# A change to a kernel

A Trainium2 kernel in Tile for eight cores. Each change is traced through the code before it is run; then its result is given, and at the end why.

## The inputs

From the reference program:

~~~python
D_MODEL = 1024
BATCH = 1
SEQ = 256
DEPTH = 2
CTX_LEN = 256
GRID_W = 64
EPS = 1e-6
CONV_W = D_MODEL // 4
CONV_K = 31
MLSTM_DH = 64
MLSTM_W = D_MODEL // 4
MLSTM_HEADS = MLSTM_W // MLSTM_DH
MLSTM_CHUNK = 64
DIFF_DH = 64
DIFF_DV = 2 * DIFF_DH
DIFF_W = D_MODEL // 2
DIFF_HEADS = DIFF_W // DIFF_DV
MIX_W = CONV_W + MLSTM_W + DIFF_W
Q_BLOCK = 128
ROPE_BASE = 10000.0
AXIS_ROT = DIFF_DH // 2
IN_SIZES = (2 * CONV_W, MLSTM_W, MLSTM_W, MLSTM_W, MLSTM_W, 4 * MLSTM_HEADS, 2 * DIFF_HEADS * DIFF_DH, 2 * DIFF_HEADS * DIFF_DH, DIFF_W)
IN_W = sum(IN_SIZES)
PEER_HEADS = 8
PEER_DK = 128
N_KEYS = 128
N_EXPERTS = N_KEYS * N_KEYS
PEER_TOPK = 16
TOKEN_BLOCK = 128
kernel_name = "hybrid_conv_mlstm_diffattn_peer_block"
_drawn_inputs = setup_float32
def setup_float32(seed: int = 0) -> dict:
    key = jax.random.key(0)
    ks = jax.random.split(key, 24)
    f32 = jnp.float32
    def nrm(k, shape, scale):
        return jax.random.normal(k, shape, f32) * scale
    gate_offset = jnp.array([0.0, 3.0, 0.0, 3.0], f32)[None, :, None]
    return {
        "x": nrm(ks[0], (BATCH, SEQ, D_MODEL), 1.0),
        "c": nrm(ks[1], (BATCH, D_MODEL), 1.0),
        "ctx": nrm(ks[2], (BATCH, CTX_LEN, D_MODEL), 1.0),
        "c_ctx": nrm(ks[3], (D_MODEL,), 1.0),
        "ada_w": nrm(ks[4], (DEPTH, D_MODEL, 6 * D_MODEL), 0.5 * D_MODEL ** -0.5),
        "ada_b": nrm(ks[5], (DEPTH, 6 * D_MODEL), 0.02),
        "norm1_g": 1.0 + nrm(ks[6], (DEPTH, D_MODEL), 0.02),
        "norm2_g": 1.0 + nrm(ks[7], (DEPTH, D_MODEL), 0.02),
        "w_in": nrm(ks[8], (DEPTH, D_MODEL, IN_W), D_MODEL ** -0.5),
        "conv_w": nrm(ks[9], (DEPTH, CONV_K, 1, CONV_W), CONV_K ** -0.5),
        "conv_b": nrm(ks[10], (DEPTH, CONV_W), 0.02),
        "conv_ln_g": 1.0 + nrm(ks[11], (DEPTH, CONV_W), 0.02),
        "conv_ln_b": nrm(ks[12], (DEPTH, CONV_W), 0.02),
        "mlstm_gate_b": gate_offset + nrm(ks[13], (DEPTH, 4, MLSTM_HEADS), 0.5),
        "mlstm_norm_g": 1.0 + nrm(ks[14], (DEPTH, MLSTM_DH), 0.02),
        "diff_lambda": nrm(ks[15], (DEPTH, 4, DIFF_DH), 0.1),
        "diff_norm_g": 1.0 + nrm(ks[16], (DEPTH, DIFF_DV), 0.02),
        "w_out": nrm(ks[17], (DEPTH, MIX_W, D_MODEL), MIX_W ** -0.5),
        "peer_wq": nrm(ks[18], (DEPTH, D_MODEL, PEER_HEADS * PEER_DK), D_MODEL ** -0.5),
        "peer_keys": nrm(ks[19], (DEPTH, PEER_HEADS, 2, N_KEYS, PEER_DK // 2), (PEER_DK // 2) ** -0.5),
        "peer_u": nrm(ks[20], (DEPTH, N_EXPERTS, D_MODEL), D_MODEL ** -0.5),
        "peer_v": nrm(ks[21], (DEPTH, N_EXPERTS, D_MODEL), PEER_HEADS ** -0.5),
        "final_g": 1.0 + nrm(ks[22], (D_MODEL,), 0.02),
    }
def setup_float32(seed=0):
    import zlib
    import numpy as np
    out = dict(_drawn_inputs(seed))
    spreads = {}
    factors = {'norm1_g': 5.138,
     'norm2_g': 4.378,
     'conv_b': 7.519,
     'conv_ln_g': 8.0,
     'conv_ln_b': 8.0,
     'mlstm_norm_g': 8.0,
     'diff_lambda': 8.0,
     'diff_norm_g': 7.298,
     'final_g': 2.828}
    for name, (base, spread) in spreads.items():
        noise = np.random.default_rng([zlib.crc32(name.encode()), seed]).standard_normal(out[name].shape)
        drawn = base * np.exp(spread * noise) if base else spread * noise
        out[name] = jnp.asarray(drawn.astype(out[name].dtype))
    for name, factor in factors.items():
        out[name] = (out[name] * factor).astype(out[name].dtype)
    return out
def setup_inputs():
    return {k: jnp.asarray(v).astype(jnp.bfloat16) for k, v in setup_float32(0).items()}
~~~

## The kernel

This version passes the check below. Parts that the changes do not touch are left out, as marked.

~~~python
import math
import numpy as np
import ml_dtypes
from concourse import mybir
import concourse.bass as bass
from concourse.kernels.custom_comms.mesh import (
    tile_mesh_allgather_device,
    tile_mesh_alltoall_device,
)
A = mybir.AluOpType
AF = mybir.ActivationFunctionType
AX = mybir.AxisListType
f32 = mybir.dt.float32
bf = mybir.dt.bfloat16
f16 = mybir.dt.float16
i32 = mybir.dt.int32
# ... lines 17 to 31 left out
def host_consts():
    c = {}
    fl = np.zeros((8, 128, 40), np.float32)
    em = np.zeros((8, 128, 128), np.float32)
    mk = np.zeros((8, 128, 2, 256), np.float32)
    p = np.arange(128)
    for r in range(8):
# ... lines 39 to 48 left out
        em[r] = (p[:, None] % 32 == p[None, :] % 32) * (p[None, :] // 32 == r % 4)
        for j in range(2):
            src = 128 * j + p[:, None]
# ... lines 52 to 83 left out
def bc(ap, shape):
    return ap.to_broadcast(shape)
# ... lines 86 to 88 left out
def _kernel(tc, ins, outs):
    nc = tc.nc
    V, S, T, G = nc.vector, nc.scalar, nc.tensor, nc.gpsimd
    hc = host_consts()
    con = {k: nc.inline_tensor(v, name="cst_" + k) for k, v in hc.items()}
    ld = nc.sync.dma_start
    with tc.sbuf_pool(name="cp", bufs=1) as C, tc.sbuf_pool(name="wp", bufs=1) as W, \
            tc.sbuf_pool(name="fp", bufs=12) as F, tc.sbuf_pool(name="mp", bufs=4) as M, \
            tc.psum_pool(name="pp", bufs=8) as PS:
        def ps(dt=f32, w=512):
            return PS.tile([128, w], dt, name="ps", tag="ps", bufs=6)
        def pu(dt=f32, w=512):
            return PS.tile([128, w], dt, name="pu", tag="pu", bufs=2)
        def fr(dt=f32, w=512):
            return F.tile([128, w], dt, name="fr", tag="fr")
        def sm(w, dt=f32):
            nb = w * (4 if dt in (f32, i32) else 2)
            return M.tile([128, w], dt, name="sm%d" % nb, tag="sm%d" % nb)
        def wt(shape, dt, name, tag, bufs=None):
            return W.tile(shape, dt, name=name, tag=tag, **({"bufs": bufs} if bufs else {}))
        opened = []
        def begin(dsts):
            cm = tc.collective(replica_groups=RG, shared_outs=dsts, sems=len(dsts))
            opened.append((cm, cm.__enter__(), dsts))
# ... lines 113 to 124 left out
        def mod_begin(l):
            modT[l] = C.tile([128, 48, 2], f32, name="modT%d" % l)
            begin([modT[l][:].rearrange("p (r c) v -> p r (c v)", r=8)])
# ... lines 128 to 143 left out
        ld(out=xin[0:32, :], in_=ins["ctx"][0, :, :])
        ld(out=xin[32:64, :], in_=ins["x"][0, :, :])
# ... lines 146 to 151 left out
        eps = C.tile([128, 1], f32, name="eps")
# ... lines 153 to 155 left out
        onesb = C.tile([128, 128], bf, name="onesb")
# ... lines 157 to 159 left out
        RO = {}
# ... lines 161 to 167 left out
        G.dma_start(out=abr[:], in_=ins["ada_b"][:, :].rearrange("l (k p) -> (l k) p", p=128))
# ... lines 169 to 174 left out
        G.dma_start(out=rows[64:66, 0:32], in_=ins["conv_b"][:, :])
        RO["cb"] = 64
        G.dma_start(out=rows[96:98, 0:64], in_=ins["mlstm_norm_g"][:, :])
# ... lines 178 to 181 left out
        def load_win(l):
            w = wt([128, 8, NWC], bf, "win", "win")
            wi = ins["w_in"]
            def part(c0, start, n, reps=1, step=0):
                if reps == 1:
                    src = wi[l, :, bass.ds(start, n) if not isinstance(start, int) else slice(start, start + n)]
                    ld(out=w[:, :, c0:c0 + n], in_=src.rearrange("(k p) c -> p k c", p=128))
                else:
                    src = wi[l, :, bass.ds(start, reps * step)].rearrange("(k p) (z c) -> p k z c", p=128, z=reps)
# ... lines 191 to 203 left out
        win_rest = load_win(0)
        wifs = [None, None]
        def make_wif(l):
            tg = fr()
            tv = tg[:, 0:256].rearrange("p (k q c) -> p k q c", q=2, c=16)
            for q in range(2):
                V.tensor_tensor(tv[:, :, q], wins[l][:, :, 544:560],
                                bc(fl[:, 6 + 16 * q:22 + 16 * q].unsqueeze(1), [128, 8, 16]), A.mult)
            ws = sm(16)
            V.tensor_reduce(ws[:].rearrange("p (k q) -> p k q", q=2), tv, AX.X, A.add)
            wif = wt([128, 8, 128], bf, "wif", "wif")
            G.tensor_copy(wif[:].rearrange("p k (q c) -> p k q c", q=2),
                          bc(ws[:].rearrange("p (k q) -> p k q", q=2).unsqueeze(3), [128, 8, 2, 64]))
            wifs[l] = wif
        pkt = C.tile([128, 1054], f32, name="pkt")
        fl = pkt[:, 0:40]
        rope = pkt[:, 40:552].rearrange("p (z t) -> p z t", z=2)
        swp = pkt[:, 552:680]
        code = pkt[:, 680:734].bitcast(i32)
        em = pkt[:, 734:798].bitcast(bf)
        mkt = pkt[:, 798:1054].bitcast(bf).rearrange("p (j t) -> p j t", j=2)
        def after(ap):
            return lambda dst: G.tensor_copy(dst, ap)
# ... lines 227 to 231 left out
        wo = [None, None]
# ... lines 233 to 262 left out
        UT = [None, None]
# ... lines 264 to 266 left out
        def u_load(l, upto):
            while uld[l] < min(upto, 16):
                i = uld[l]
                st = M.tile([128, 1024], bf, name="ust", tag="ust", bufs=3)
                ld(out=st[:], in_=ins["peer_u"][l, 128 * i:128 * i + 128, :])
                ust[l, i] = st[:]
                uld[l] += 1
        def u_load4(l, tag, gate=None):
            i = uld[l]
            st = wt([128, 4, 1024], bf, "ustx", tag)
# ... lines 277 to 285 left out
        def u_fill(l, n, engs="VS"):
            for _ in range(n):
                i = unext[l]
                if i >= 16:
                    return
                if UT[l] is None:
                    UT[l] = wt([128, 8, 2048], bf, "UT", "UT")
                u_load(l, i + 1)
                unext[l] += 1
                ahead = uld[l] - unext[l]
                pt = pu(bf, 1024)
                for k in range(8):
                    T.transpose(pt[:, 128 * k:128 * k + 128], ust[l, i][:, 128 * k:128 * k + 128], ident[:])
                dst = UT[l][:, :, 128 * i:128 * i + 128]
                src = pt[:].rearrange("p (k j) -> p k j", k=8)
                if engs[i % len(engs)] == "V":
                    V.tensor_copy(dst, src)
                else:
                    S.activation(dst, src, AF.Copy)
                if ahead < 3:
                    u_load(l, i + 4)
        cp_ = pu(bf, 1024)
        T.transpose(cp_[:, 0:16], crow[:], ident[0:16, 0:16])
        cT = C.tile([128, 16], f32, name="cT")
        V.tensor_copy(cT[:], cp_[:, 0:16])
        abT = C.tile([128, 12], f32, name="abT")
        sg = C.tile([128, 16], f32, name="sg")
        S.activation(sg[:], cT[:], AF.Exp, scale=-1.0)
# ... lines 314 to 316 left out
        s4 = C.tile([128, 4, 8], f16, name="s4")
# ... lines 318 to 320 left out
        xT = C.tile([128, 2, 8, 32], f32, name="xT")
        xp = pu(bf, 1024)
        for k in range(8):
            T.transpose(xp[:, 64 * k:64 * k + 64], xin[:, 128 * k:128 * k + 128], ident[0:64, 0:64])
        V.tensor_copy(xT[:].rearrange("p h k u -> p k h u"), xp[:, 0:512].rearrange("p (k h u) -> p k h u", k=8, h=2))
        ion = C.tile([128, 128], i32, name="ion")
# ... lines 327 to 334 stand in the diff
        G.memset(bd[64:128, 64:128], 1.0)
        UB = C.tile([128, 2, 284], f16, name="UB")
        G.memset(UB[:], 0.0)
        w1 = C.tile([64, 512], f32, name="w1")
        G.memset(w1[32:64, :], 1.0)
        w2 = C.tile([64, 512], f32, name="w2")
        G.memset(w2[0:32, :], 1.0 / 32)
        vS = C.tile([128, 4, 65], f16, name="vS")
        G.memset(vS[:], 1.0)
        id16 = C.tile([128, 128], f16, name="id16")
        G.tensor_copy(id16[:], ident[:])
        vec = C.tile([128, 98], f32, name="vec")
        def vcol(key, l, n):
            return vec[:, RO[key] + l * n:RO[key] + (l + 1) * n]
        def rsq(out, in_, scale, n):
            t = sm(n)
            S.activation(t[:], in_, AF.Ln, scale=scale, bias=eps[:])
            S.activation(out, t[:], AF.Exp, scale=-0.5)
        def pstat(xv, nh, eng="S"):
            NT = 32 * nh
            sq = fr(bf, 1024)
            sqv = sq[:, 0:8 * NT].rearrange("p (h k u) -> p h k u", k=8, u=32)
# ... lines 357 to 364 left out
            rs = sm(64)
# ... lines 366 to 371 left out
        def mod_mm(l):
            pm = pu()
            for ct in range(6):
                for k in range(8):
                    T.matmul(pm[:, 4 * ct:4 * ct + 4], lhsT=ada[l, k // 4][:, k % 4, 128 * ct:128 * ct + 128],
                             rhs=s4[:, :, k], start=(k == 0), stop=(k == 7))
            mod = modc[l]
            pv = pm[:, 0:24].rearrange("p (c v) -> p c v", v=4)
            V.tensor_tensor(mod[:], pv[:, :, 0:2], bc(abT[:, 6 * l:6 * l + 6].unsqueeze(2), [128, 6, 2]), A.add)
            V.tensor_tensor(mod[:], pv[:, :, 2:4], mod[:], A.add)
            gather([mod[:].rearrange("p c v -> p (c v)")])
# ... lines 383 to 386 left out
        def make_A(l, which=(0, 1)):
            for q, (nm, lst, m) in enumerate((("n1", A1, 1), ("n2", A2, 4))):
                if q not in which:
                    continue
                t = C.tile([128, 2, 8], f32, name="A_%s%d" % (nm, l))
                V.scalar_tensor_tensor(t[:], mchunk(l, m), 1.0, bc(vcol(nm, l, 8).unsqueeze(1), [128, 2, 8]),
# ... lines 393 to 399 left out
        ap_ = pu(bf, 1024)
        T.transpose(ap_[:, 0:12], abr[:], ident[0:12, 0:12])
        V.tensor_copy(abT[:], ap_[:, 0:12])
        mod_mm(0)
# ... lines 404 to 418 stand in the diff
        begin([hTt[0, hf][:, :, a].rearrange("p r k u -> p r (k u)") for a in range(2) for hf in range(2)])
        V.tensor_copy(rows[64:66, 32:128].rearrange("p (g c) -> p g c", g=3), bc(rows[64:66, 0:32].unsqueeze(1), [2, 3, 32]))
        V.tensor_copy(rows[96:98, 64:128], rows[96:98, 0:64])
        vp = pu(bf, 1024)
        T.transpose(vp[:, 0:98], rows[:], ident[0:98, 0:98])
        V.tensor_copy(vec[:], vp[:, 0:98])
        CW = [None, None]
        cbm = C.tile([128, 2], f32, name="cbm")
        def make_conv(l):
            pc = pu()
            cw4 = sm(128, bf)
            G.tensor_copy(cw4[0:32, :].rearrange("p (g c) -> p g c", g=4), bc(cwr[:, l, :].unsqueeze(1), [32, 4, 32]))
            T.matmul(pc[:, 0:32], lhsT=cw4[0:32, :], rhs=ident[0:32, 0:32], start=True, stop=True)
            wsel = sm(8)
            for g in range(4):
                V.tensor_copy(wsel[32 * g:32 * g + 32, :],
                              pc[32 * g:32 * g + 32, 0:32].rearrange("p (j g) -> p j g", g=4)[:, :, g])
            CW[l] = wt([128, 8, 128], bf, "CW", "CW%d" % l)
            for j in range(8):
                G.tensor_scalar(CW[l][:, j, :], em, wsel[:, j:j + 1], None, A.mult)
        gsel = C.tile([128, 4, 16], f32, name="gsel")
# ... lines 440 to 452 stand in the diff
            lsum = sm(4)
            V.tensor_reduce(lsum[:], lpr[:].rearrange("p (a d) -> p a d", a=4), AX.X, A.add)
            lex = sm(4)
            S.activation(lex[:], lsum[:], AF.Exp)
            for l in range(2):
                li = 0.8 - 0.6 * math.exp(-0.3 * l)
                V.tensor_tensor(nlam[:, l:l + 1], lex[:, 2 * l + 1:2 * l + 2], lex[:, 2 * l:2 * l + 1], A.subtract)
                V.tensor_scalar(nlam[:, l:l + 1], nlam[:, l:l + 1], -li, None, A.add)
# ... lines 461 to 474 stand in the diff
                V.tensor_tensor(xnv[:, h], xnv[:, h], bc(shc[:, h0 + h].unsqueeze(2), [128, 8, 32]), A.add)
                S.activation(hi[:, h], xnv[:, h], AF.Copy)
            for h in range(nh):
                V.tensor_tensor(lo[:, h], xnv[:, h], hi[:, h], A.subtract)
        def modnorm(xv, nh, h0, Am, shc, hi, lo):
            xa = fr()
            xav = xa[:, 0:256 * nh].rearrange("p (h k u) -> p h k u", k=8, u=32)
            sq = fr(bf, 1024)
            sqv = sq[:, 0:256 * nh].rearrange("p (h k u) -> p h k u", k=8, u=32)
            S.activation(sqv, xv, AF.Square)
            for h in range(nh):
                V.tensor_tensor(xav[:, h], xv[:, h], bc(Am[:, h0 + h].unsqueeze(2), [128, 8, 32]), A.mult)
            pss = pu()
            NT = 32 * nh
            for k in range(8):
                T.matmul(pss[:, 0:NT].rearrange("p (h u) -> p h u", h=nh), lhsT=onesb[:], rhs=sqv[:, :, k, :],
                         start=(k == 0), stop=(k == 7))
            rs = sm(64)
            rsq(rs[:, 0:NT], pss[:, 0:NT], 1.0 / 1024, NT)
            rv = rs[:, 0:NT].rearrange("p (h u) -> p h u", h=nh)
            for h in range(nh):
                V.tensor_tensor(xav[:, h], xav[:, h], bc(rv[:, h].unsqueeze(1), [128, 8, 32]), A.mult)
                V.tensor_tensor(xav[:, h], xav[:, h], bc(shc[:, h0 + h].unsqueeze(2), [128, 8, 32]), A.add)
                S.activation(hi[:, h], xav[:, h], AF.Copy)
# ... lines 499 to 514 stand in the diff
            h0 = 2 - nh
            xv = xT[:, h0:2]
            NC_ = 256 * nh
            c0 = 512 - NC_
# ... lines 519 to 521 left out
            hv = wt([128, 2, 8, 8, 32], f16, "hv", HV_TAG[l])
            for hf in range(2):
                G.tensor_copy(hv[:, hf], hT[hf][:, :, 0].rearrange("p r k u -> p k r u"))
            gate = after(hT[1][0:1, 7, 1, 7, 31:32])
# ... lines 526 to 530 left out
                u_load4(0, "X5")
                load_keys(0)
            else:
# ... lines 534 to 541 stand in the diff
                        for hf in range(half0, 2):
                            o = out[:, 256 * (hf - half0):256 * (hf - half0) + 256]
# ... lines 544 to 551 left out
            pIF = ps()
            pQK = ps()
            pM = ps()
            proj(pIF[:], wI, [0], True, False)
            proj(pQK[:], wD, [0], True, False)
# ... lines 557 to 562 stand in the diff
            S.activation(ab, ab, AF.Exp, scale=-1.0)
            S.activation(ab, ab, AF.Ln, bias=one1[0:64, :])
# ... lines 565 to 568 left out
            S.activation(qk[:], pQK[:], AF.Copy)
            qT = fr()[0:64, :]
            kT = fr()[0:64, :]
            if l == 0:
                S.activation(qT[:, 0:256], pQK[0:64, 0:256], AF.Copy)
            S.activation(kT[:, 0:256], pQK[64:128, 0:256], AF.Copy)
            pSw = pu()
# ... lines 576 to 580 left out
            V.tensor_tensor_scan(Bf, bc(one1[0:64, :], [64, 512]), lf, 0.0, A.mult, A.add)
            S.mul(Bf, Bf, fl[0:64, 0:1])
# ... lines 583 to 586 left out
            qis = list(range(2 * h0, 4))
            nk_ = lambda qi: 256 if qi < 2 else 512
            mqT = fr()[0:64, :]
            mkT = fr()[0:64, :]
            S.activation(mqT, pM[0:64, :], AF.Copy)
            S.activation(mkT, pM[64:128, :], AF.Copy, scale=0.125)
            for qi in qis:
                if qi == 1:
                    pS[1] = pS[0][:, 256:512]
                else:
                    pS[qi] = ps()[:]
                T.matmul(pS[qi][:, 0:nk_(qi)], lhsT=qT[:, 128 * qi:128 * qi + 128], rhs=kT[:, 0:nk_(qi)],
                         start=True, stop=True)
            Bb = fr()[0:64, :]
            V.tensor_tensor_scan(Bb[:, 255::-1], bc(one1[0:64, :], [64, 256]), lf[:, 255::-1], 0.0, A.mult, A.add)
            V.tensor_tensor_scan(Bb[:, 511:255:-1], bc(one1[0:64, :], [64, 256]), lf[:, 511:255:-1], Bb[:, 0:1], A.mult, A.add)
            Bn = fr()[0:64, :]
            V.scalar_tensor_tensor(Bn, Bb, fl[0:64, 1:2], Bf, A.mult, A.add)
            c_ = fr()[0:64, :]
# ... lines 606 to 613 stand in the diff
                pr[qi] = fr(f16, 1024)
                S.activation(pr[qi][:, 0:nk_(qi)], pS[qi][:, 0:nk_(qi)], AF.Exp, scale=0.125, bias=mx[qi][:, 1:2],
                             accum_out=mx[qi][:, 2:3])
            nf = fr()[0:64, :]
            V.tensor_tensor_scan(nf, c_, bc(zer1[0:64, :], [64, 512]), 0.0, A.max, A.max)
            S.mul(nf, nf, fl[0:64, 4:5])
            nb = fr()[0:64, :]
            V.tensor_tensor_scan(nb[:, 255::-1], c_[:, 255::-1], bc(zer1[0:64, :], [64, 256]), 0.0, A.max, A.max)
            V.tensor_tensor_scan(nb[:, 511:255:-1], c_[:, 511:255:-1], bc(zer1[0:64, :], [64, 256]), nb[:, 0:1], A.max, A.max)
            V.scalar_tensor_tensor(w2[32:64, :], nb[32:64, :], fl[32:64, 5:6], nf[32:64, :], A.mult, A.add)
            for qi in qis:
                smax(qi)
            dvS = wt([128, 4, 128], f16, "dvS", "dvS")
            pV = [ps(), ps()]
            for i in range(4):
                half, r0 = i // 2, 4 * (i % 2)
                dst = pV[i // 2][:, 192 * (i % 2):192 * (i % 2) + 192]
                for k in range(8):
                    T.matmul(dst, lhsT=hv[:, half, k, r0:r0 + 4, :].rearrange("p r u -> p (r u)"),
                             rhs=w[:, k, 256:448], start=(k == 0), stop=(k == 7))
            for q in range(2):
                pv = pV[q][:, 0:384].rearrange("p (i c) -> p i c", i=2)
                S.activation(vS[:, 2 * q:2 * q + 2, 0:64], pv[:, :, 0:64], AF.Copy)
# ... lines 637 to 642 stand in the diff
            S.activation(sgm[0:32, 0:NC_], pA[32:64, 0:NC_], AF.Exp, scale=-1.0)
            S.activation(sgm[0:32, 0:NC_], sgm[0:32, 0:NC_], AF.Ln, bias=one1[0:32, :])
            S.activation(sgm[0:32, 0:NC_], sgm[0:32, 0:NC_], AF.Exp, scale=-1.0)
            def norm_p():
                for qi in qis:
                    V.reciprocal(mx[qi][:, 3:4], mx[qi][:, 2:3])
                    V.tensor_scalar(pr[qi][:, 0:nk_(qi)], pr[qi][:, 0:nk_(qi)], mx[qi][:, 3:4], None, A.mult)
# ... lines 650 to 656 stand in the diff
                return ap.rearrange("p (h s u) -> p h s u", s=8, u=32)
            dw, mP = [], []
            for j in range(4):
                t0 = 256 * max(h0, j // 2)
                n = 512 - t0
                pD = ps()
# ... lines 663 to 667 left out
                S.activation(dj[:, 0:n], pD[:, 0:n], AF.Exp)
                pSm = ps()
                T.matmul(pSm[:, 0:n], lhsT=mkT[:, 128 * j:128 * j + 128], rhs=mqT[:, t0:512], start=True, stop=True)
# ... lines 671 to 686 stand in the diff
                pt = pu(f16, 1024)
                for kt in range(nk // 128):
                    T.transpose(pt[:, 128 * kt:128 * kt + 128], pr[qi][:, 128 * kt:128 * kt + 128], id16[:])
                src = pt[:, 0:nk].rearrange("p (k q) -> p k q", q=128)
                dst = PT[:, 0:nk // 128, 128 * qi:128 * qi + 128]
                if qi % 2 == 0:
                    V.tensor_copy(dst, src)
                else:
                    S.activation(dst, src, AF.Copy)
# ... lines 696 to 720 stand in the diff
                T.matmul(pm4[:, i:i + 1], lhsT=mt[32:33, 128 * i:128 * i + 128], rhs=one1[32:33, :],
                         start=True, stop=True)
            for i in range(2 * h0, 4):
# ... lines 724 to 727 left out
            nI = 4 - 2 * h0
            pNv = pN[:, 65 * 2 * h0:260].rearrange("p (i c) -> p i c", c=65)
            den = sm(4)
            emt = sm(4)
            S.activation(emt[:, 0:nI], pm4[:, 2 * h0:4], AF.Exp, scale=-1.0)
            S.activation(den[:, 0:nI], pNv[:, :, 64], AF.Abs)
            V.tensor_tensor(den[:, 0:nI], den[:, 0:nI], emt[:, 0:nI], A.max)
            V.reciprocal(den[:, 0:nI], den[:, 0:nI])
            h2m = fr(f16, 1024)
# ... lines 737 to 752 stand in the diff
                for rr in range(4):
                    T.matmul(p1v[:, q], lhsT=id16[:], rhs=rcv[:, 4 * q + rr, 0:3, :], start=(rr == 0), stop=(rr == 3))
            hsm, yc, og = p1v[:, :, 0, :], p1v[:, :, 1, :], p1v[:, :, 2, :]
            od = fr()
            odv = od[:, 0:4 * NT].rearrange("p (h t) -> p h t", h=4)
            rv = rcv[:].rearrange("p (h s) a t -> p h s a t", s=2)
            V.scalar_tensor_tensor(odv, rv[:, :, 1, 3, :], nlam[:, l:l + 1], rv[:, :, 0, 3, :], A.mult, A.add)
            sq = fr(bf, 1024)
            sq2 = fr()
            V.tensor_tensor(sq[:, 2 * NT:6 * NT], od[:, 0:4 * NT], od[:, 0:4 * NT], A.mult)
            S.activation(sq2[:, 0:2 * NT].rearrange("p (q t) -> p q t", q=2), yc, AF.Square)
# ... lines 764 to 817 stand in the diff
                V.tensor_tensor(tv, pd, bc(mchunk(l, m)[:, h, n0:n1].unsqueeze(2), [128, n1 - n0, 32]), A.mult)
                V.tensor_tensor(xT[:, h, n0:n1], xT[:, h, n0:n1], tv, A.add)
            pyv = py[:, 0:8 * NT].rearrange("p (k h u) -> p k h u", k=8, h=nh)
            for h in range(nh):
                resid(pyv[:, :, h, :], 2, h0 + h)
            _tap("xm%d" % l, xT[:])
            h2 = wt([128, 2, nh, 8, 32], f16, "h2", "hs")
            modnorm(xv, nh, h0, A2[l], mchunk(l, 3), h2[:, 0], h2[:, 1])
            gather([h2[:, 0].rearrange("p h k u -> p (h k u)")])
            grs = []
            def gr_begin():
                gr = wt([128, 8, 16, 32], f16, "GRt", "GR", 2)
                grs.append(gr)
                begin([gr[:].rearrange("p r i u -> p r (i u)")])
# ... lines 832 to 838 stand in the diff
                for a in range(2):
                    for k in range(8):
# ... lines 841 to 843 left out
            qh = fr(f16, 1024)
            S.activation(qh[:, 0:8 * NT], pq[:, 0:8 * NT], AF.Copy)
            V.tensor_tensor(qh[:, 512:512 + 8 * NT], pq[:, 0:8 * NT], qh[:, 0:8 * NT], A.subtract)
            gate = after(h2T[0:1, 7, 0, 7, 31:32])
# ... lines 848 to 852 left out
            else:
                load_v(1, 2, gate)
                load_v(1, 3)
            NG = 128 // NT
            HG = 8 // NG
            nb_ = HG // 2
            psc = [ps() for _ in range(nb_)]
            for b in range(nb_):
                for a in range(2):
# ... lines 862 to 870 stand in the diff
                for _ in range(n):
                    i = uh[0]
                    uh[0] += 1
                    while unext[l] < min(i + 2, 16):
                        u_fill(l, 1, "VS")
                    pH = ps()
                    for k in range(8):
                        T.matmul(pH[:, 0:NC_].rearrange("p (h r u) -> p h r u", r=8, u=32),
                                 lhsT=UT[l][:, k, 128 * i:128 * i + 128],
                                 rhs=h2T[:, :, :, k, :].rearrange("p r h u -> p h r u"),
                                 start=(k == 0), stop=(k == 7))
                    S.activation(act[:, i, :], pH[:, 0:NC_], AF.Gelu)
            st = sm(HG * 32)
            stv = st[:].rearrange("p (h a k) -> p h a k", a=2, k=16)
            for b in range(nb_):
                en = fr()
                V.scalar_tensor_tensor(en[:].bitcast(i32).rearrange("p (r n) -> p r n", n=128),
                                       psc[b][:].bitcast(i32).rearrange("p (r n) -> p r n", n=128), -128, bc(ion[:].unsqueeze(1), [128, 4, 128]),
                                       A.bitwise_and, A.bitwise_or)
                for r in range(4):
                    o = st[:, 16 * (4 * b + r):16 * (4 * b + r) + 16]
                    row = en[:, 128 * r:128 * r + 128]
                    V.max(o[:, 0:8], row)
                    V.match_replace(row, o[:, 0:8], row, -3e38)
                    V.max(o[:, 8:16], row)
            iti = sm(HG * 32, i32)
            V.tensor_scalar(iti[:], st[:].bitcast(i32), 127, None, A.bitwise_and)
            HK = HG * 16
            H(2 if l == 0 else 3)
            itx = [fr(f16, 1024) for _ in range(2)]
            itv = iti[:].rearrange("p (h a k) -> p h a k", a=2, k=16)
            for a in range(2):
                S.activation(itx[a][:, 0:16 * HK].rearrange("p (j h k) -> p j h k", h=HG, k=16),
                             bc(itv[:, :, a, :].rearrange("p h j -> p j h").unsqueeze(3), [128, 16, HG, 16]), AF.Copy)
            cand = fr()
            cv = cand[:, 0:HG * NCAND].rearrange("p (h c) -> p h c", c=NCAND)
            c0_ = 0
            for a0, na, nbb in CAND:
                o = cv[:, :, c0_:c0_ + na * nbb].rearrange("p h (a b) -> p h a b", b=nbb)
                V.tensor_tensor(o, bc(stv[:, :, 0, a0:a0 + na].unsqueeze(3), [128, HG, na, nbb]),
                                bc(stv[:, :, 1, 0:nbb].unsqueeze(2), [128, HG, na, nbb]), A.add)
                c0_ += na * nbb
            V.scalar_tensor_tensor(cv.bitcast(i32), cv.bitcast(i32), -256,
                                   bc(code.unsqueeze(1), [128, HG, NCAND]), A.bitwise_and, A.bitwise_or)
            best = sm(HK)
            for h in range(HG):
# ... lines 917 to 921 left out
            X3 = M.tile([128, 3, HK], f16, name="X3", tag="X3", bufs=1)
            gx = sm(HK)
            gxv = gx[:].rearrange("p (h k) -> p h k", k=16)
            V.tensor_tensor(gxv, bv, bc(bv[:, :, 0:1], [128, HG, 16]), A.subtract)
            abi = sm(HG * 32, i32)
            V.tensor_scalar(abi[:, 0:HK], best[:].bitcast(i32), 4, 15, A.logical_shift_right, A.bitwise_and)
            V.tensor_scalar(abi[:, HK:2 * HK], best[:].bitcast(i32), 15, None, A.bitwise_and)
            abf = sm(HG * 32, f16)
            V.tensor_copy(abf[:], abi[:])
            H(4 if l == 0 else 3)
            S.preload_act_table_set("natural_log_exp_and_others")
# ... lines 933 to 941 stand in the diff
                    o = X3[:, a, :] if nn == HK else eq[:, 0:nn]
                    V.tensor_tensor(o, eq[:, 0:nn], eq[:, nn:2 * nn], A.add)
                    nn //= 2
            gs = sm(4)
            V.tensor_reduce(gs[:, 0:HG], gxv, AX.X, A.add)
            V.reciprocal(gs[:, 0:HG], gs[:, 0:HG])
            V.tensor_tensor(X3[:, 2, :].rearrange("p (h k) -> p h k", k=16), gxv,
                            bc(gs[:, 0:HG].unsqueeze(2), [128, HG, 16]), A.mult)
            H(2)
            _tap("X3%d" % l, X3[:])
            pid3 = pu()
            for q in range(3):
                for g in range(NG):
                    T.matmul(pid3[HK * g:HK * g + HK, NT * q:NT * q + NT], lhsT=X3[:, q, :],
                             rhs=id16[:, NT * g:NT * g + NT], start=True, stop=True)
            K3 = M.tile([128, 3, NT], f16, name="K3", tag="K3", bufs=1)
            V.tensor_copy(K3[:], pid3[:, 0:3 * NT].rearrange("p (q t) -> p q t", q=3))
            GR = grs
            for hf in range(nh):
                GS = wt([128, 128, 32], f16, "GSt", "GS", 2)
# ... lines 962 to 999 left out
            def out_piece(hf, q0, q1):
                nd = 2 * (q1 - q0)
                PO = wt([128, 8, nd, 32], f16, "PO", "GS", 2)
                for q in ((2, 3, 0, 1) if q1 - q0 == 4 else range(q0, q1)):
                    for d in range(2):
# ... lines 1005 to 1008 left out
                        dst = PO[:, :, 2 * (q - q0) + d, :]
                        src = pd[:, 0:256].rearrange("p (s u) -> p s u", u=32)
# ... lines 1011 to 1031 left out
        pbeg, outp, inp = layer(0, 4, 3)
# ... lines 1033 to 1050 left out
        pbeg, outp, inp = layer(1, 4, 3)
# ... lines 1052 to 1061 left out
        rs = pstat(xT[:, 1:2], 1)
# ... lines 1063 to 1075 left out
~~~

## The check

Each version is built for the chip and then run in the instruction-level simulator with its race detector on. The run must end, and the outputs must be finite and agree with the reference within bounds. A version can fail by a data race, a semaphore race, a deadlock, NaN or inf, wrong values, a read of memory that it has not written, or a refusal by the build. The simulator fills memory that was never written with NaN and refuses most reads of bytes that still belong to an earlier tile. Tile gives a tile its slot at its first write; tiles of one tag take their slots in the order in which the code first writes them, while other ready work may be reordered; a deadlock over slots is found when the kernel is built. The race detector takes semaphore waits and drains, with what follows from them, as order. Queue order serves between TensorE's matmuls and transposes, except in the row-tile case below; on another engine it does not order a compute instruction's write after an earlier compute instruction's read, whatever the distance. It also counts as data races, when nothing orders them, two engines on one PSUM bank and 32-partition quadrant, reads included; two matmuls from different row tiles of one tiling mode into one bank and quadrant; and two Pool instructions in which different Q7 cores both read or both write the same 16 partitions, the cores being counted from each operand's start partition. A wait on an engine's compute instruction covers its earlier compute instructions. Most reads of SBUF or PSUM bytes last written under another tensor's name are refused, padding included.

## Change 1, to the kernel above

~~~diff
--- before.py
+++ after.py
@@ -327,8 +327,6 @@
         G.iota(ion[:], pattern=[[1, 128]], base=0, channel_multiplier=0)
         ix = C.tile([128, 128, 8], f16, name="ix")
         G.tensor_copy(ix[:], bc(ion[:].unsqueeze(2), [128, 128, 8]))
-        ia = C.tile([128, 16, 64], f16, name="ia")
-        G.tensor_copy(ia[:], bc(ion[:, 0:16].unsqueeze(2), [128, 16, 64]))
         bd = C.tile([128, 128], bf, name="bd")
         G.memset(bd[:], 0.0)
         G.memset(bd[0:64, 0:64], 1.0)
@@ -404,15 +402,6 @@
         gate = after(modc[0][0:1, 0, 0:1])
         gate(pkt[0:1, 0:1])
         ld(out=pkt[:], in_=con["pk"][bass.ds(pid, 1), :, :].rearrange("o p k -> (o p) k"))
-        win_rest()
-        gb = C.tile([128, 32], bf, name="gb")
-        ld(out=gb[:], in_=ins["mlstm_gate_b"][:, :, :].rearrange("l g h -> (l g h)").partition_broadcast(128))
-        dl = C.tile([128, 512], bf, name="dl")
-        ld(out=dl[:], in_=ins["diff_lambda"][:, :, :].rearrange("l g h -> (l g h)").partition_broadcast(128))
-        cwr = C.tile([32, 2, 32], bf, name="cwr")
-        G.memset(cwr[:], 0.0)
-        ld(out=cwr[0:31, :, :], in_=ins["conv_w"][:, :, 0, :].rearrange("l k c -> k l c"))
-        u_load(0, 3)
         hTt = {}
         for hf in range(2):
             hTt[0, hf] = wt([128, 8, 2, 8, 32], f16, "hT", H_TAG[0][hf])
@@ -440,13 +429,14 @@
         ifb = C.tile([128, 4], f32, name="ifb")
         nlam = C.tile([128, 2], f32, name="nlam")
         gd = C.tile([128, 2], f32, name="gd")
-        def make_small():
-            V.tensor_scalar(cbm[:], vec[:, RO["cb"]:RO["cb"] + 2], fl[:, 2:3], None, A.mult)
+        def make_ifb():
             for l in range(2):
                 for q in range(2):
                     V.tensor_tensor(gsel[:, 2 * l + q, :], gb[:, 16 * l:16 * l + 16],
                                     fl[:, 6 + 16 * q:22 + 16 * q], A.mult)
             V.tensor_reduce(ifb[:], gsel[:], AX.X, A.add)
+        def make_small():
+            V.tensor_scalar(cbm[:], vec[:, RO["cb"]:RO["cb"] + 2], fl[:, 2:3], None, A.mult)
             lpr = sm(256)
             dlv = dl[:].rearrange("p (a b d) -> p a b d", a=4, b=2)
             V.tensor_tensor(lpr[:].rearrange("p (a d) -> p a d", a=4), dlv[:, :, 0, :], dlv[:, :, 1, :], A.mult)
@@ -461,14 +451,11 @@
                 V.tensor_scalar(gd[:, l:l + 1], vcol("dng", l, 1), 1.0 - li, None, A.mult)
         KT = [None, None]
         def make_keys(l):
-            KT[l] = wt([128, 8, 256], bf, "KT", "PT")
-            G.memset(KT[l][:], 0.0)
+            KT[l] = wt([128, 8, 128], bf, "KT", "KT")
             kp = pu(bf, 1024)
             for h in range(8):
                 T.transpose(kp[:, 128 * h:128 * h + 128], keyr[l][:, h, :, :].rearrange("p a d -> p (a d)"), ident[:])
-            kv = kp[:].rearrange("p (h n) -> p h n", h=8)
-            V.tensor_copy(KT[l][0:64, :, 0:128], kv[0:64])
-            S.activation(KT[l][64:128, :, 128:256], kv[64:128], AF.Copy)
+            S.activation(KT[l][:], kp[:].rearrange("p (h n) -> p h n", h=8), AF.Copy)
         def mod_hl(xnv, nh, h0, Am, shc, hi, lo):
             for h in range(nh):
                 V.tensor_tensor(xnv[:, h], xnv[:, h], bc(Am[:, h0 + h].unsqueeze(2), [128, 8, 32]), A.mult)
@@ -499,16 +486,21 @@
             for h in range(nh):
                 V.tensor_tensor(lo[:, h], xav[:, h], hi[:, h], A.subtract)
         hs0 = wt([128, 2, 2, 8, 32], f16, "hs", "hs")
-        make_wif(0)
-        make_conv(0)
-        u_fill(0, 1)
         make_A(0, (0,))
         mod_hl(xnv, 2, 0, A1[0], mchunk(0, 0), hs0[:, 0], hs0[:, 1])
         gather([hs0[:, a, hf].rearrange("p k u -> p (k u)") for a in range(2) for hf in range(2)])
+        win_rest(after(hs0[0:1, 1, 1, 7, 31:32]))
+        gb = C.tile([128, 32], bf, name="gb")
+        ld(out=gb[:], in_=ins["mlstm_gate_b"][:, :, :].rearrange("l g h -> (l g h)").partition_broadcast(128))
+        dl = C.tile([128, 512], bf, name="dl")
+        ld(out=dl[:], in_=ins["diff_lambda"][:, :, :].rearrange("l g h -> (l g h)").partition_broadcast(128))
+        cwr = C.tile([32, 2, 32], bf, name="cwr")
+        G.memset(cwr[:], 0.0)
+        ld(out=cwr[0:31, :, :], in_=ins["conv_w"][:, :, 0, :].rearrange("l k c -> k l c"))
+        u_load(0, 3)
         _tap("hs0", hs0[:])
+        make_wif(0)
         make_A(0, (1,))
-        u_fill(0, 2)
-        make_small()
         def layer(l, u_mix, u_tok):
             nh = 2 - l
             NT = 32 * nh
@@ -534,8 +526,9 @@
                 load_wo(1, gate)
                 u_load4(1, "X4")
                 u_load4(1, "X5")
-            if l == 0:
-                mod_begin(1)
+            snd = wt([128, 8, 4, NT], f16, "snd", "GS", 2)
+            rcv = wt([128, 8, 4, NT], f16, "rcv", "GS", 2)
+            begin([rcv[:].rearrange("p r a t -> p r (a t)")])
             def proj(out, lhs, passes, first, last, half0=0):
                 for a in passes:
                     for k in range(8):
@@ -557,6 +550,8 @@
             proj(pIF[:], wI, [1], False, True)
             proj(pQK[:], wD, [1], False, True)
             proj(pM[:], wM, [0], True, False)
+            if l == 0:
+                make_ifb()
             bf_ = ifb[64:128, 2 * l + 1:2 * l + 2]
             ab = fr()[0:64, :]
             S.activation(ab, pIF[64:128, :], AF.Abs, bias=bf_)
@@ -606,8 +601,9 @@
             V.scalar_tensor_tensor(c_, pIF[0:64, :], ifb[0:64, 2 * l:2 * l + 1], Bn, A.add, A.subtract)
             S.activation(w1[0:32, :], c_[0:32, :], AF.Copy)
             mx, pr = {}, {}
+            mxt = M.tile([128, 16], f32, name="mxt", tag="mxt", bufs=1)
             def smax(qi):
-                mx[qi] = sm(4)
+                mx[qi] = mxt[:, 4 * qi:4 * qi + 4]
                 V.tensor_reduce(mx[qi][:, 0:1], pS[qi][:, 0:nk_(qi)], AX.X, A.max)
                 V.tensor_scalar(mx[qi][:, 1:2], mx[qi][:, 0:1], -0.125, None, A.mult)
             def sexp(qi):
@@ -637,6 +633,10 @@
                 S.activation(dvS[:, 2 * q:2 * q + 2, :], pv[:, :, 64:192], AF.Copy)
             for qi in qis:
                 sexp(qi)
+            if l == 0:
+                make_small()
+                make_conv(0)
+                make_conv(1)
             pA = ps()
             proj(pA[0:96, 0:NC_], wA, [0], True, True, h0)
             sgm = fr()
@@ -650,7 +650,6 @@
             u16 = fr(f16, 1024)
             oS = fr(f16, 1024)
             S.activation(oS[64:96, 0:NC_], pA[64:96, 0:NC_], AF.Copy)
-            snd = wt([128, 8, 4, NT], f16, "snd", "GS", 2)
             def slot(j):
                 return snd[:, :, j, :].rearrange("p s (h u) -> p h s u", u=32)
             def pview(ap):
@@ -671,16 +670,15 @@
                 pj = fr(f16, 1024)
                 V.tensor_tensor(pj[:, t0:512], pSm[:, 0:n], dj[:, 0:n], A.mult)
                 mP.append(pj)
-                if j == 1:
-                    V.tensor_tensor(u16[0:32, 0:NC_], pA[0:32, 0:NC_], sgm[0:32, 0:NC_], A.mult)
-                    norm_p()
-                    for g in range(4):
-                        src = u16[0:32, 0:NC_].rearrange("p (s t) -> p s t", t=256)
-                        dst = UB[32 * g:32 * g + 32, 0:nh, 15 - g:271 - g]
-                        if g % 2 == 0:
-                            G.tensor_copy(dst, src)
-                        else:
-                            V.tensor_copy(dst, src)
+            V.tensor_tensor(u16[0:32, 0:NC_], pA[0:32, 0:NC_], sgm[0:32, 0:NC_], A.mult)
+            norm_p()
+            for g in range(4):
+                src = u16[0:32, 0:NC_].rearrange("p (s t) -> p s t", t=256)
+                dst = UB[32 * g:32 * g + 32, 0:nh, 15 - g:271 - g]
+                if g % 2 == 0:
+                    G.tensor_copy(dst, src)
+                else:
+                    V.tensor_copy(dst, src)
             PT = wt([128, 4, 512], f16, "PT", "PT")
             for qi in qis:
                 nk = nk_(qi)
@@ -696,25 +694,6 @@
             mt = fr()
             V.scalar_tensor_tensor(mt[32:64, :], w2[32:64, :], -32.0, Bn[32:64, :], A.mult, A.add)
             load_wq(l)
-            if l == 0:
-                mod_mm(1)
-            rcv = wt([128, 8, 4, NT], f16, "rcv", "GR", 2)
-            begin([rcv[:].rearrange("p r a t -> p r (a t)")])
-            pC = ps()
-            for j in range(8):
-                T.matmul(pC[:, 0:NC_].rearrange("p (s t) -> p s t", t=256), lhsT=CW[l][:, j, :],
-                         rhs=UB[:, 0:nh, 4 * j:4 * j + 256], start=(j == 0), stop=(j == 7))
-            S.activation(slot(1), pview(pC[:, 0:NC_]), AF.Identity, bias=cbm[:, l:l + 1])
-            pO = ps()
-            for half in range(h0, 2):
-                nkt = 2 if half == 0 else 4
-                for kt in range(nkt):
-                    T.matmul(pO[:, 256 * half:256 * half + 256], lhsT=dvS[:, kt, :],
-                             rhs=PT[:, kt, 256 * half:256 * half + 256], start=(kt == 0), stop=(kt == nkt - 1))
-            V.tensor_copy(slot(3), pview(pO[:, c0:512]))
-            pOg = pu()
-            T.matmul(pOg[:, 0:NC_], lhsT=em[64:96, :], rhs=oS[64:96, 0:NC_], start=True, stop=True)
-            S.activation(slot(2), pview(pOg[:, 0:NC_]), AF.Copy)
             pN = ps()
             pm4 = pu()
             for i in range(2 * h0, 4):
@@ -737,16 +716,34 @@
             h2v = h2m[:, 0:128 * nI].rearrange("p (i g e) -> p i g e", g=2, e=64)
             for g in range(2):
                 V.tensor_tensor(h2v[:, :, g, :], pNv[:, :, 0:64], bc(den[:, 0:nI].unsqueeze(2), [128, nI, 64]), A.mult)
+            pC = ps()
+            for j in range(8):
+                T.matmul(pC[:, 0:NC_].rearrange("p (s t) -> p s t", t=256), lhsT=CW[l][:, j, :],
+                         rhs=UB[:, 0:nh, 4 * j:4 * j + 256], start=(j == 0), stop=(j == 7))
+            S.activation(slot(1), pview(pC[:, 0:NC_]), AF.Identity, bias=cbm[:, l:l + 1])
+            pO = ps()
+            for half in range(h0, 2):
+                nkt = 2 if half == 0 else 4
+                for kt in range(nkt):
+                    T.matmul(pO[:, 256 * half:256 * half + 256], lhsT=dvS[:, kt, :],
+                             rhs=PT[:, kt, 256 * half:256 * half + 256], start=(kt == 0), stop=(kt == nkt - 1))
+            V.tensor_copy(slot(3), pview(pO[:, c0:512]))
+            pOg = pu()
+            T.matmul(pOg[:, 0:NC_], lhsT=em[64:96, :], rhs=oS[64:96, 0:NC_], start=True, stop=True)
+            S.activation(slot(2), pview(pOg[:, 0:NC_]), AF.Copy)
+            make_keys(l)
             ph = pu(f16, 1024)
             for i in range(nI):
                 T.transpose(ph[:, 128 * i:128 * i + 128], h2v[:, i, :, :].rearrange("p g e -> p (g e)"), id16[:])
             S.mul(slot(0), pview(ph[:, 0:NC_]), fl[:, 3:4])
             _tap("snd%d" % l, snd[:])
             a2a(snd[:].rearrange("p s a t -> p s (a t)"))
+            if l == 0:
+                mod_begin(1)
+                mod_mm(1)
             h2T = wt([128, 8, nh, 8, 32], f16, "h2T", H2_TAG[l])
             begin([h2T[:].rearrange("p r h k u -> p r (h k u)")])
             u_fill(l, u_mix)
-            make_keys(l)
             p1 = ps()
             p1v = p1[:, 0:6 * NT].rearrange("p (q a t) -> p q a t", q=2, a=3)
             for q in range(2):
@@ -764,54 +761,57 @@
             S.activation(sq[:, 0:2 * NT].rearrange("p (q t) -> p q t", q=2), hsm, AF.Square)
             V.tensor_copy(sq2[:, 2 * NT:4 * NT].rearrange("p (q t) -> p q t", q=2), yc)
             pst = ps()
+            T.matmul(pst[:, 2 * NT:6 * NT], lhsT=onesb[:], rhs=sq[:, 2 * NT:6 * NT], start=True, stop=True)
             for q in range(2):
                 T.matmul(pst[:, 6 * NT:7 * NT], lhsT=ones[:], rhs=sq2[:, (2 + q) * NT:(3 + q) * NT],
                          start=(q == 0), stop=(q == 1))
             for q in range(2):
                 T.matmul(pst[:, 7 * NT:8 * NT], lhsT=ones[:], rhs=sq2[:, q * NT:(q + 1) * NT],
                          start=(q == 0), stop=(q == 1))
-            T.matmul(pst[:, 2 * NT:6 * NT], lhsT=onesb[:], rhs=sq[:, 2 * NT:6 * NT], start=True, stop=True)
             T.matmul(pst[:, 0:2 * NT], lhsT=bd[:], rhs=sq[:, 0:2 * NT], start=True, stop=True)
+            u_fill(l, 2)
             rs = fr()
             mu = sm(64)
-            S.mul(mu[:, 0:NT], pst[:, 6 * NT:7 * NT], 1.0 / 256)
             mu2 = sm(64)
+            mix = wt([128, 8, NT], f16, "mix", "mix")
+            ez = fr()
+            S.activation(ez[:, 2 * NT:4 * NT].rearrange("p (q t) -> p q t", q=2), og, AF.Exp, scale=-1.0)
+            S.activation(rs[:, 2 * NT:6 * NT], pst[:, 2 * NT:6 * NT], AF.Ln, scale=1.0 / 128, bias=eps[:])
+            S.activation(rs[:, 2 * NT:6 * NT], rs[:, 2 * NT:6 * NT], AF.Exp, scale=-0.5)
+            V.tensor_scalar(mu[:, 0:NT], pst[:, 6 * NT:7 * NT], 1.0 / 256, None, A.mult)
             V.tensor_tensor(mu2[:, 0:NT], mu[:, 0:NT], mu[:, 0:NT], A.mult)
             V.scalar_tensor_tensor(mu2[:, 0:NT], pst[:, 7 * NT:8 * NT], 1.0 / 256, mu2[:, 0:NT], A.mult, A.subtract)
             V.tensor_scalar(mu2[:, 0:NT], mu2[:, 0:NT], 0.0, None, A.max)
             S.activation(rs[:, 6 * NT:7 * NT], mu2[:, 0:NT], AF.Ln, bias=eps[:])
-            S.activation(rs[:, 2 * NT:6 * NT], pst[:, 2 * NT:6 * NT], AF.Ln, scale=1.0 / 128, bias=eps[:])
+            S.activation(rs[:, 6 * NT:7 * NT], rs[:, 6 * NT:7 * NT], AF.Exp, scale=-0.5)
             S.activation(rs[:, 0:2 * NT], pst[:, 0:2 * NT], AF.Ln, scale=1.0 / 64, bias=eps[:])
-            S.activation(rs[:, 0:7 * NT], rs[:, 0:7 * NT], AF.Exp, scale=-0.5)
-            mix = wt([128, 8, NT], f16, "mix", "mix")
+            S.activation(rs[:, 0:2 * NT], rs[:, 0:2 * NT], AF.Exp, scale=-0.5)
             z = fr()
             zv = z[:, 0:2 * NT].rearrange("p (q t) -> p q t", q=2)
             ycs = sq2[:, 2 * NT:4 * NT].rearrange("p (q t) -> p q t", q=2)
             V.tensor_tensor(zv, ycs, bc(mu[:, 0:NT].unsqueeze(1), [128, 2, NT]), A.subtract)
+            V.scalar_tensor_tensor(mix[:, 4:8, :].rearrange("p h t -> p (h t)"), od[:, 0:4 * NT], gd[:, l:l + 1],
+                                   rs[:, 2 * NT:6 * NT], A.mult, A.mult)
             V.tensor_tensor(zv, zv, bc(rs[:, 6 * NT:7 * NT].unsqueeze(1), [128, 2, NT]), A.mult)
             for q in range(2):
                 V.tensor_scalar(zv[:, q, :], zv[:, q, :], vcol("clg", l, 2)[:, q:q + 1], vcol("clb", l, 2)[:, q:q + 1],
                                 A.mult, A.add)
-            ez = fr()
-            S.activation(ez[:, 2 * NT:4 * NT].rearrange("p (q t) -> p q t", q=2), og, AF.Exp, scale=-1.0)
             S.activation(ez[:, 0:2 * NT], z[:, 0:2 * NT], AF.Exp, scale=-1.0)
-            V.scalar_tensor_tensor(mix[:, 4:8, :].rearrange("p h t -> p (h t)"), od[:, 0:4 * NT], gd[:, l:l + 1],
-                                   rs[:, 2 * NT:6 * NT], A.mult, A.mult)
             S.activation(ez[:, 0:4 * NT], ez[:, 0:4 * NT], AF.Ln, bias=one1[:])
             S.activation(ez[:, 0:4 * NT], ez[:, 0:4 * NT], AF.Exp, scale=-1.0)
-            V.tensor_tensor(mix[:, 0:2, :], zv, ez[:, 0:2 * NT].rearrange("p (q t) -> p q t", q=2), A.mult)
             hr = fr()
             hrv = hr[:, 0:2 * NT].rearrange("p (q t) -> p q t", q=2)
             V.tensor_tensor(hrv, hsm, rs[:, 0:2 * NT].rearrange("p (q t) -> p q t", q=2), A.mult)
             V.scalar_tensor_tensor(mix[:, 2:4, :].rearrange("p q t -> p (q t)"), hr[:, 0:2 * NT], vcol("mng", l, 1),
                                    ez[:, 2 * NT:4 * NT], A.mult, A.mult)
+            V.tensor_tensor(mix[:, 0:2, :], zv, ez[:, 0:2 * NT].rearrange("p (q t) -> p q t", q=2), A.mult)
             _tap("mix%d" % l, mix[:])
-            u_fill(l, 2)
             py = ps()
-            for d in range(8):
-                for k in range(8):
-                    T.matmul(py[:, NT * d:NT * d + NT], lhsT=wo[l][:, k, 128 * d:128 * d + 128], rhs=mix[:, k, :],
-                             start=(k == 0), stop=(k == 7))
+            for ks in ((4, 5, 6, 7), (2, 3), (0, 1)):
+                for d in range(8):
+                    for k in ks:
+                        T.matmul(py[:, NT * d:NT * d + NT], lhsT=wo[l][:, k, 128 * d:128 * d + 128], rhs=mix[:, k, :],
+                                 start=(k == 4 and d == 0), stop=(k == 1 and d == 7))
             def resid(pd, m, h, n0=0, n1=8, np_=8):
                 tmp = fr()
                 tv = tmp[:, 0:32 * (n1 - n0)].rearrange("p (k u) -> p k u", u=32)
@@ -832,7 +832,6 @@
             gr_begin()
             if l == 0:
                 make_A(1)
-                make_conv(1)
             u_fill(l, u_tok)
             pq = ps()
             for h in range(8):
@@ -862,9 +861,13 @@
                     for hh in range(2 * b, 2 * b + 2):
                         for g in range(NG):
                             h = HG * g + hh
-                            T.matmul(psc[b][NT * g:NT * g + NT, 256 * (hh % 2):256 * (hh % 2) + 256],
-                                     lhsT=qh[:, 512 * a + NT * h:512 * a + NT * h + NT], rhs=KT[l][:, h, :],
-                                     start=(a == 0 and hh % 2 == 0), stop=(a == 1 and hh % 2 == 1))
+                            for z in range(2):
+                                c_o = 256 * (hh % 2) + 128 * z
+                                T.matmul(psc[b][NT * g:NT * g + NT, c_o:c_o + 128],
+                                         lhsT=qh[64 * z:64 * z + 64, 512 * a + NT * h:512 * a + NT * h + NT],
+                                         rhs=KT[l][64 * z:64 * z + 64, h, :],
+                                         start=(a == 0 and hh % 2 == 0 and z == 0),
+                                         stop=(a == 1 and hh % 2 == 1 and z == 1))
             act = wt([128, 16, NC_], f16, "act", "B2")
             uh = [0]
             def H(n):
@@ -933,9 +936,9 @@
             S.activation(gx[:], gx[:], AF.Exp)
             for a in range(2):
                 eq = fr(f16, 1024)
-                e3 = eq[:, 0:16 * HK].rearrange("p (j m) -> p j m", m=HK)
-                V.tensor_tensor(e3, bc(abf[:, HK * a:HK * a + HK].unsqueeze(1), [128, 16, HK]), ia[:, :, 0:HK],
-                                A.is_equal)
+                e3 = eq[:, 0:16 * HK].rearrange("p (j m z) -> p j m z", j=16, z=8)
+                V.tensor_tensor(e3, bc(abf[:, HK * a:HK * a + HK].rearrange("p (m z) -> p m z", z=8).unsqueeze(1), [128, 16, HK // 8, 8]),
+                                bc(ix[:, 0:16, :].unsqueeze(2), [128, 16, HK // 8, 8]), A.is_equal)
                 V.tensor_tensor(eq[:, 0:16 * HK], eq[:, 0:16 * HK], itx[a][:, 0:16 * HK], A.mult)
                 nn = 8 * HK
                 while nn >= HK:
~~~

### Trace

1. Hunks in order.
 - `ia` (f16 [128,16,64], 2048 B) is deleted.
 - `win_rest()`, `gb`, `dl`, `cwr` and `u_load(0, 3)` move behind the first `gather`, and `win_rest` now takes `after(hs0[...])`.
 - `make_small` is split; `gsel`/`ifb` go to `make_ifb`.
 - `KT` goes from [128,8,256] in tag "PT" to [128,8,128] in tag "KT", without its zero blocks.
 - Early `make_wif`, `make_conv` and `u_fill` calls are moved or dropped.
 - `snd` and `rcv` both take tag "GS", and `rcv`'s `begin` moves to the start of the layer; `mod_begin(1)` and `mod_mm(1)` go behind `a2a`.
 - `mx[qi]` becomes slices of `mxt`.
 - `u16`, `norm_p` and the `UB` copies leave the j loop.
 - `pC`, `pO`, `pOg` come after `pN`; `make_keys` comes before `ph`.
 - `pst` and the norm code are reordered; `py` accumulates in three groups of k.
 - The `psc` scores use K=64 halves.
 - `e3` compares against `ix` in four dims.

2. Moved loads. Does anything read `gb`, `dl` or `cwr` before its load? `make_ifb` runs in layer 0 after the `pM` projection, and `make_small` and `make_conv` after `sexp`; all follow the `ld` lines. `make_wif(0)` now follows `win_rest(...)`. The `win_rest` body is left out, so what it does with its gate is not visible. `ifb` is written by `make_ifb` before `bf_` is read by `S.activation(ab, ...)`. `cbm`, `nlam`, `gd` and `CW[0]`, `CW[1]` are written before `pC` and the mix. These orders hold.

3. Small tiles. `make_small` takes `lsum = sm(4)` and `lex = sm(4)` of tag sm16, which has 4 bufs. With four `mx` tiles still alive that could have blocked. `mxt` has a tag of its own, and slices `4*qi:4*qi+4` for qi 0..3 cover columns 0..15. Column 0 is written by `tensor_reduce`, 1 by `tensor_scalar`, 2 by `accum_out`, 3 by `reciprocal`, each before its read. That removes the sm16 conflict.

4. Space. `ia` gives back 2048 B; `KT` alone takes 8*128*2 = 2048 B; `mxt` adds 64 B before padding. `rcv` at 8*4*64*2 = 4096 B fits the 8192 B slots of "GS". Growth is tiny, and the total cannot be formed from the printed lines.

5. Collectives. Are destinations opened and consumed in one order? After the change: `rcv` begin, `a2a`, `mod_begin(1)`, `mod_mm(1)` with its `gather`, then `h2T` begin. Each open destination is used before the next opens. The bodies of `gather` and `a2a` are left out. In layer 1, the two "GS" slots were last `PO`; those are consumed before layer 1's `hT` is complete. No cycle is visible here.

6. Tag "fr", 12 bufs, layer 0, with `u16` after the loop. Can the ring run dry at j=2? Live are `pr` 4, `sgm`, `oS`, `Bn`, `mqT`, `mkT`, `pj0`, `pj1` = 11; `dj2` makes 12 and `pj2` would be the 13th. The release must come from `mqT`/`mkT`, whose last reader is the `pSm` matmul of j=3. That matmul reads only `mkT` and `mqT` and writes a "ps" slot: `pA`, `pSm2`, `pD3` and `pSm3` need 4 of 6, so it can go first. Then `pj2` makes 11, `dj3` (after `dj2` frees) 11, `pj3` 12, and `u16` takes the place of `dj3`. It is tight but free of a cycle on the printed lines. What `dw` keeps lies in left-out lines.

7. Tag "ps" in the same loop. `pA` now stays until `u16`. If `pSm` at j=2 is to take `pA`'s slot, `u16` would free it, but `u16` shares "fr" order with the `pj` tiles. Five slots remain besides `pA`, and each `pD`/`pSm` is freed by its own `dj`/`pj`, so `pA`'s slot need not be the one that frees.

8. Tag "pu", 2 bufs: `pm4` is read by `emt` before `pOg` is needed; `pOg` is evacuated by `slot(2)`, `kp` by one `S.activation`, then `ph`. These are short chains.

9. `py`. The first matmul, k=4 and d=0, has `start`; d=1..7 write other columns without it. Per the Trainium skill's PSUM page, `first_mm` clears the bits of the whole bank over the quadrants written, so their first writes overwrite and later k add. 8*64 = 512 columns is one bank. Every matmul has K=128. The sums are right.

10. `pst`: each start/stop group is complete before the next one starts, so a cleared bit harms no open group. `rs` columns 2NT:6NT, 6NT:7NT and 0:2NT are each written before use. Values are unchanged.

11. `e3`: HK=64, shape [128,16,8,8]; `ix[:, 0:16, :]` holds j at every z, so the comparison is the one `ia` gave, with element order j, m*8+z. It is correct.

12. `KT` values. Partitions 0-63 hold keys of a=0 and 64-127 those of a=1. Each z takes `qh[64*z:64*z+64, ...]` against `KT[l][64*z:64*z+64, h, :]` into 128 columns at `256*(hh%2)+128*z`, the columns the zero blocks served before. Only z=0 of hh%2==0 and a=0 has `start`; z=1 finds clear bits and overwrites. Arithmetic agrees with the old scores.

13. Ordering of those matmuls. Layer 0: NT=64, NG=2, HG=4, nb_=2. First trip b=0, a=0, hh=0, g=0: z=0 reads partitions 0-63, row tile 0, and writes `psc[0][0:64, 0:128]`. The next instruction, z=1, reads partitions 64-127, row tile 64, and writes `psc[0][0:64, 128:256]`. Both are K=64, M=64, the same tiling mode, the same 2 KiB bank and the same quadrants 0 and 1; the columns are disjoint. Does disjointness help? The Trainium skill's PSUM page states that two TensorE writes from different row tiles into one bank and quadrant collide, and that software must order them.

14. Does anything order them? Both sit on the TensorE queue, nothing stands between, no other engine touches `psc` until the scores are complete, and the only order given between two matmuls is queue order. The check does not take queue order between different row tiles of one tiling mode in one bank and quadrant. Tile serializes pairs of two engines on a bank but not TensorE row tiles, so no wait appears. The middle trip (g=1, partitions 64-127) and the last one (a=1, hh=3, in `psc[1]`) repeat the pair. Layer 1, NT=32, M=32, also pairs row tiles 0 and 64 in each quadrant. The old form used `KT[l][:, h, :]` with K=128, a single row tile.

15. Weighing. The `psc` pair collides on every schedule, because the two instructions are always issued side by side with no wait between. The slot pressure of step 6 is a build-time doubt, and it closes on the printed lines. Values would be right if order held, so the forecast is a PSUM race reported in layer 0's key scores.

Verdict before the run: it fails with a data race (chance of passing: 6 in 100).

### Result

The version failed with a data race.

~~~text
concourse.bass_interp.WorkerRaceCondition: Worker process crashed during simulation: 1 (exit code 1), 2 (exit code 1), 3 (exit code 1), 4 (exit code 1), 5 (exit code 1), 6 (exit code 1), 7 (exit code 1), 8 (exit code 1)
Worker 1 raised bass_rust.PsumBankConflict: PSUM bank conflict (core 0): PE WRITE(ps_1259) and the earlier PE WRITE(ps_1259) both use PSUM bank 4, partitions 0-31, and nothing orders them: the earlier instruction is PE instruction #1219 and engine PE is only synchronized with PE instructions through #1217. PSUM collision: two Tensor Engine matmuls from different row tiles (stationary operands at SBUF partitions 0 and 64, tiling mode 64x64) write the same PSUM bank quadrant (partitions 0-63 and 0-63) without ordering. The PE array runs different row tiles of one tiling mode concurrently; on trn [cut]
Prior Instruction I-1261 :  PE Matmult out=[dt.float32@ps_1259_set:[[512, 64], [1, 128]]] in=[dt.bfloat16@KT_775_set:[[1024, 64], [1, 128]], dt.float16@fr_1235_set:[[1024, 64], [1, 64]]] start_tensor_calc=True stop_tensor_calc=False tile_size=(64, 64) tile_position=(0, 0) ldweights=False  layer=timed_kernel
Current Instruction I-1262 :  PE Matmult out=[dt.float32@ps_1259_set+128:[[512, 64], [1, 128]]] in=[dt.bfloat16@KT_775_set+65536:[[1024, 64], [1, 128]], dt.float16@fr_1235_set+65536:[[1024, 64], [1, 64]]] start_tensor_calc=False stop_tensor_calc=False tile_size=(64, 64) tile_position=(64, 0) ldweights=False  layer=timed_kernel
Prior Instruction Traceback:
File "kernel.py", line 88, in kernel
_kernel(tc, ins, outs)
File "kernel.py", line 1035, in _kernel
pbeg, outp, inp = layer(0, 4, 3)
File "kernel.py", line 866, in layer
T.matmul(psc[b][NT * g:NT * g + NT, c_o:c_o + 128],
~~~

## Trying a fix

Steps 13 and 14 found this fault: I-1261 is the z=0 matmul at tile_position (0, 0) and I-1262 the z=1 matmul at (64, 0), at ps_1259+128 in bank 4. A repair must give each z its own PSUM tile, in both layers.

~~~diff
--- before.py
+++ after.py
@@ -855,18 +855,14 @@
             NG = 128 // NT
             HG = 8 // NG
-            nb_ = HG // 2
-            psc = [ps() for _ in range(nb_)]
-            for b in range(nb_):
-                for a in range(2):
-                    for hh in range(2 * b, 2 * b + 2):
-                        for g in range(NG):
-                            h = HG * g + hh
-                            for z in range(2):
-                                c_o = 256 * (hh % 2) + 128 * z
-                                T.matmul(psc[b][NT * g:NT * g + NT, c_o:c_o + 128],
-                                         lhsT=qh[64 * z:64 * z + 64, 512 * a + NT * h:512 * a + NT * h + NT],
-                                         rhs=KT[l][64 * z:64 * z + 64, h, :],
-                                         start=(a == 0 and hh % 2 == 0 and z == 0),
-                                         stop=(a == 1 and hh % 2 == 1 and z == 1))
+            psc = [ps() for _ in range(2)]
+            for a in range(2):
+                for hh in range(HG):
+                    for g in range(NG):
+                        h = HG * g + hh
+                        for z in range(2):
+                            T.matmul(psc[z][NT * g:NT * g + NT, 128 * hh:128 * hh + 128],
+                                     lhsT=qh[64 * z:64 * z + 64, 512 * a + NT * h:512 * a + NT * h + NT],
+                                     rhs=KT[l][64 * z:64 * z + 64, h, :],
+                                     start=(a == 0 and hh == 0), stop=(a == 1 and hh == HG - 1))
             act = wt([128, 16, NC_], f16, "act", "B2")
             uh = [0]
@@ -886,11 +882,11 @@
             st = sm(HG * 32)
             stv = st[:].rearrange("p (h a k) -> p h a k", a=2, k=16)
-            for b in range(nb_):
+            for z in range(2):
                 en = fr()
-                V.scalar_tensor_tensor(en[:].bitcast(i32).rearrange("p (r n) -> p r n", n=128),
-                                       psc[b][:].bitcast(i32).rearrange("p (r n) -> p r n", n=128), -128, bc(ion[:].unsqueeze(1), [128, 4, 128]),
+                V.scalar_tensor_tensor(en[:, 0:128 * HG].bitcast(i32).rearrange("p (r n) -> p r n", n=128),
+                                       psc[z][:, 0:128 * HG].bitcast(i32).rearrange("p (r n) -> p r n", n=128), -128, bc(ion[:].unsqueeze(1), [128, HG, 128]),
                                        A.bitwise_and, A.bitwise_or)
-                for r in range(4):
-                    o = st[:, 16 * (4 * b + r):16 * (4 * b + r) + 16]
+                for r in range(HG):
+                    o = st[:, 16 * (2 * r + z):16 * (2 * r + z) + 16]
                     row = en[:, 128 * r:128 * r + 128]
                     V.max(o[:, 0:8], row)
~~~

Each `psc[z]` now sees one row tile, so queue order suffices. `HG` heads fill 512 columns in layer 0 and 256 in layer 1; `st` keeps its order through `16 * (2 * r + z)`. Layer 1 holds two "ps" and two "fr" tiles where it held one, as layer 0 already does. The larger risk is a fault behind the first one, in the moved collectives or in layer 1, which the stopped run never reached. Chance of passing: 70 in 100.

The patched version passed the check.

The run confirms that one bank per row tile ends the collision and that the values hold in both layers; the patched version was not run on a chip. It cures the fault, adds no wait and keeps the compact `KT`.

"must give each z its own PSUM tile" is too strong: an ordering wait would also serve. "which the stopped run never reached" is false for layer 0's `a2a`, whose data `qh` needs.

## Why change 1 failed

The deciding rule is in the message and on the Trainium skill's PSUM page: matmuls from different row tiles of one tiling mode may not write one bank and quadrant at the same time, and software must order them. Queue order does not serve across row tiles, and disjoint columns do not help.

Before the change, `rhs=KT[l][:, h, :]` used K=128, so there was only one row tile.

The hazard is real on a chip too: the page gives error 1004 as measured for such pairs at 4 or more columns per matmul, and these write 128.

The trace in hindsight. The forecast of the trace was right, and steps 13 and 14 decided it. The message bears them out for a layer 0 pair; the layer 1 pair was never run in its failing form.

The live count in step 6 recounts to 11, but what `dw` keeps is left out. Steps 2 and 5 rest partly on the unseen `win_rest`, `gather` and `a2a` bodies. That the build ended settles the slot-deadlock doubt of steps 6 to 8, and the patched version shows that the values hold in simulation for the lines it shares. The `psc[b]` layout of step 12 was never run to its end.

Step 1 says that the loads move behind "the first `gather`"; `mod_mm(0)` already ends in a `gather` that stood before them, so it is the `hs0` gather that they now follow.

To carry over. When a K=128 matmul is split into two K=64 halves at partitions 0 and 64, check that the halves write different PSUM banks; disjoint columns of one bank and quadrant do not separate row tiles.
